# Front-end modulation and projection reorder, transposed D in the block inversion, and interleaved last expert loads

A Trainium2 kernel in raw Bass, reviewed for correctness before it was run.

## The reference

~~~python
import math
import jax, jax.numpy as jnp
from jax import lax
import numpy as np
D_MODEL = 1024
BATCH = 1
SEQ = 512
DEPTH = 1
HEAD_DIM = 64
ATTN_HEADS = 8
ATTN_KV_HEADS = 2
ATTN_WIDTH = ATTN_HEADS * HEAD_DIM
KV_WIDTH = ATTN_KV_HEADS * HEAD_DIM
WINDOW = 128
BLOCK = 128
RWKV_HEADS = 8
RWKV_WIDTH = RWKV_HEADS * HEAD_DIM
MIX_WIDTH = ATTN_WIDTH + RWKV_WIDTH
DECAY_LORA = 64
ICLR_LORA = 64
GATE_LORA = 128
ATTN_COLS = ATTN_WIDTH + 2 * KV_WIDTH
RWKV_COLS = 3 * RWKV_WIDTH + DECAY_LORA + ICLR_LORA + GATE_LORA
IN_COLS = ATTN_COLS + RWKV_COLS
PEER_HEADS = 8
PEER_NKEYS = 128
PEER_EXPERTS = PEER_NKEYS * PEER_NKEYS
PEER_QDIM = 256
PEER_HALF = PEER_QDIM // 2
PEER_TOPK = 16
PEER_CHUNK = 128
LN_EPS = 1e-5
GN_EPS = 64e-5
kernel_name = 'hymba_swa_sink_rwkv7_peer_deepnorm_adaln'
def _layer_norm(x, g, b):
    xf = x.astype(jnp.float32)
    mu = jnp.mean(xf, axis=-1, keepdims=True)
    var = jnp.mean(jnp.square(xf - mu), axis=-1, keepdims=True)
    return ((xf - mu) * lax.rsqrt(var + LN_EPS)).astype(x.dtype) * g + b
def _sliding_window_sink_attention(q, k, v, sink):
    B, S, H, Dh = q.shape
    KV = k.shape[2]
    G = H // KV
    NB = S // BLOCK
    qb = q.reshape(B, NB, BLOCK, KV, G, Dh)
    kb = k.reshape(B, NB, BLOCK, KV, Dh)
    vb = v.reshape(B, NB, BLOCK, KV, Dh)
    prev = lambda t: jnp.concatenate([jnp.zeros_like(t[:, :1]), t[:, :-1]], axis=1)
    kw = jnp.concatenate([prev(kb), kb], axis=2)
    vw = jnp.concatenate([prev(vb), vb], axis=2)
    s = jnp.einsum('bnqkgd,bnjkd->bnkgqj', qb, kw).astype(jnp.float32) * (Dh ** -0.5)
    qpos = jnp.arange(BLOCK)[:, None] + BLOCK
    kpos = jnp.arange(2 * BLOCK)[None, :]
    dist = qpos - kpos
    allowed = (dist >= 0) & (dist < WINDOW)
    valid = (jnp.arange(NB)[:, None] * BLOCK - BLOCK + kpos) >= 0
    mask = allowed[None, :, :] & valid[:, None, :]
    s = jnp.where(mask[None, :, None, None, :, :], s, -jnp.inf)
    sink_l = sink.astype(jnp.float32).reshape(KV, G)[None, None, :, :, None, None]
    m = jnp.maximum(jnp.max(s, axis=-1, keepdims=True), sink_l)
    p = jnp.exp(s - m)
    p = p / (jnp.sum(p, axis=-1, keepdims=True) + jnp.exp(sink_l - m))
    o = jnp.einsum('bnkgqj,bnjkd->bnqkgd', p.astype(v.dtype), vw)
    return o.reshape(B, S, H * Dh)
def _rwkv7_time_mix(p, mu, w0, w2, a0, a2, g2, k_k, k_a, r_k, lnx_g, lnx_b):
    B, S, _ = p.shape
    p_prev = jnp.pad(p, ((0, 0), (1, 0), (0, 0)))[:, :-1]
    p = p + (p_prev - p) * mu
    o0 = RWKV_WIDTH
    r = p[..., 0:o0]
    k = p[..., o0:2 * o0]
    v = p[..., 2 * o0:3 * o0]
    wd = p[..., 3 * o0:3 * o0 + DECAY_LORA]
    ad = p[..., 3 * o0 + DECAY_LORA:3 * o0 + DECAY_LORA + ICLR_LORA]
    gd = p[..., 3 * o0 + DECAY_LORA + ICLR_LORA:]
    w_log = -jax.nn.softplus(-(w0 + jnp.tanh(wd) @ w2)) - 0.5
    decay = jnp.exp(-jnp.exp(w_log.astype(jnp.float32)))
    a = jax.nn.sigmoid(a0 + ad @ a2)
    g = jax.nn.sigmoid(gd) @ g2
    hs = lambda t: t.reshape(B, S, RWKV_HEADS, HEAD_DIM)
    r, k, v, a, decay = hs(r), hs(k), hs(v), hs(a), hs(decay)
    kk = hs(k.reshape(B, S, RWKV_WIDTH) * k_k).astype(jnp.float32)
    kk = kk * lax.rsqrt(jnp.maximum(jnp.sum(kk * kk, axis=-1, keepdims=True), 1e-24))
    k = k * (1.0 + (a - 1.0) * hs(jnp.broadcast_to(k_a, (B, S, RWKV_WIDTH))))
    f32 = jnp.float32
    tm = lambda t: jnp.moveaxis(t.astype(f32), 1, 0)
    xs = (tm(r), tm(decay), tm(k), tm(v), tm(-kk), tm(kk * a.astype(f32)))
    def step(state, inp):
        r_t, w_t, k_t, v_t, na_t, b_t = inp
        sa = jnp.einsum('bhvk,bhk->bhv', state, na_t)
        state = state * w_t[:, :, None, :] + sa[..., None] * b_t[:, :, None, :] + v_t[..., None] * k_t[:, :, None, :]
        return state, jnp.einsum('bhvk,bhk->bhv', state, r_t)
    state0 = jnp.zeros((B, RWKV_HEADS, HEAD_DIM, HEAD_DIM), f32)
    _, ys = lax.scan(step, state0, xs)
    y = jnp.moveaxis(ys, 0, 1)
    mean = jnp.mean(y, axis=-1, keepdims=True)
    var = jnp.mean(jnp.square(y - mean), axis=-1, keepdims=True)
    y = ((y - mean) * lax.rsqrt(var + GN_EPS)).reshape(B, S, RWKV_WIDTH).astype(p.dtype) * lnx_g + lnx_b
    bonus = jnp.sum(r * k * r_k, axis=-1, keepdims=True) * v
    return (y + bonus.reshape(B, S, RWKV_WIDTH)) * g
def _peer(h, wq, subkeys, U, V):
    B, S, D = h.shape
    T = B * S
    hf = h.reshape(T, D)
    q = (hf @ wq).reshape(T, PEER_HEADS, 2, PEER_HALF)
    s = jnp.einsum('thcd,hcnd->thcn', q, subkeys).astype(jnp.float32)
    sv, si = lax.top_k(s, PEER_TOPK)
    cand = sv[:, :, 0, :, None] + sv[:, :, 1, None, :]
    cidx = si[:, :, 0, :, None] * PEER_NKEYS + si[:, :, 1, None, :]
    fv, fpos = lax.top_k(cand.reshape(T, PEER_HEADS, PEER_TOPK * PEER_TOPK), PEER_TOPK)
    fidx = jnp.take_along_axis(cidx.reshape(T, PEER_HEADS, PEER_TOPK * PEER_TOPK), fpos, axis=-1)
    gates = jax.nn.softmax(fv, axis=-1).astype(h.dtype)
    def chunk(args):
        xc, ic, gc = args
        u = jnp.take(U, ic, axis=0)
        act = jax.nn.gelu(jnp.einsum('chkd,cd->chk', u, xc), approximate=False)
        vv = jnp.take(V, ic, axis=0)
        return jnp.einsum('chk,chkd->cd', gc * act, vv)
    nc = T // PEER_CHUNK
    y = lax.map(chunk, (hf.reshape(nc, PEER_CHUNK, D),
                        fidx.reshape(nc, PEER_CHUNK, PEER_HEADS, PEER_TOPK),
                        gates.reshape(nc, PEER_CHUNK, PEER_HEADS, PEER_TOPK)))
    return y.reshape(B, S, D)
def setup_inputs(seed: int = 0) -> dict:
    key = jax.random.key(seed)
    ks = jax.random.split(key, 32)
    L, D = DEPTH, D_MODEL
    beta = (8.0 * DEPTH) ** -0.25
    nrm = lambda i, shape, sc: jax.random.normal(ks[i], shape, jnp.float32) * sc
    uni = lambda i, shape, lo, hi: jax.random.uniform(ks[i], shape, jnp.float32, lo, hi)
    return {
        'x': nrm(0, (BATCH, SEQ, D), 1.0),
        'c': nrm(1, (BATCH, D), 1.0),
        'ada_w': nrm(2, (L, D, 6 * D), 0.5 * D ** -0.5),
        'ada_b': nrm(3, (L, 6 * D), 0.02),
        'w_in': nrm(4, (L, D, IN_COLS), D ** -0.5),
        'attn_sink': nrm(5, (L, ATTN_HEADS), 1.0),
        'shift_mu': uni(6, (L, RWKV_COLS), 0.0, 1.0),
        'decay_w0': uni(7, (L, RWKV_WIDTH), -6.0, 1.0),
        'decay_w2': nrm(8, (L, DECAY_LORA, RWKV_WIDTH), 0.5 * DECAY_LORA ** -0.5),
        'iclr_a0': nrm(9, (L, RWKV_WIDTH), 0.5),
        'iclr_a2': nrm(10, (L, ICLR_LORA, RWKV_WIDTH), 0.5 * ICLR_LORA ** -0.5),
        'gate_g2': nrm(11, (L, GATE_LORA, RWKV_WIDTH), GATE_LORA ** -0.5),
        'k_k': 0.85 + nrm(12, (L, RWKV_WIDTH), 0.05),
        'k_a': 1.0 + nrm(13, (L, RWKV_WIDTH), 0.05),
        'r_k': nrm(14, (L, RWKV_HEADS, HEAD_DIM), 0.1),
        'lnx_g': 1.0 + nrm(15, (L, RWKV_WIDTH), 0.05),
        'lnx_b': nrm(16, (L, RWKV_WIDTH), 0.02),
        'w_out': nrm(17, (L, MIX_WIDTH, D), beta * MIX_WIDTH ** -0.5),
        'ln1_g': 1.0 + nrm(18, (L, D), 0.05),
        'ln1_b': nrm(19, (L, D), 0.02),
        'peer_wq': nrm(20, (L, D, PEER_HEADS * PEER_QDIM), D ** -0.5),
        'peer_subkeys': nrm(21, (L, PEER_HEADS, 2, PEER_NKEYS, PEER_HALF), PEER_HALF ** -0.5),
        'peer_u': nrm(22, (L, PEER_EXPERTS, D), D ** -0.5),
        'peer_v': nrm(23, (L, PEER_EXPERTS, D), beta),
        'ln2_g': 1.0 + nrm(24, (L, D), 0.05),
        'ln2_b': nrm(25, (L, D), 0.02),
    }
def reference(x, c, ada_w, ada_b, w_in, attn_sink, shift_mu, decay_w0, decay_w2, iclr_a0, iclr_a2,
              gate_g2, k_k, k_a, r_k, lnx_g, lnx_b, w_out, ln1_g, ln1_b, peer_wq, peer_subkeys,
              peer_u, peer_v, ln2_g, ln2_b):
    B, S, D = x.shape
    alpha = (2.0 * DEPTH) ** 0.25
    cs = jax.nn.silu(c)
    for l in range(DEPTH):
        mod = cs @ ada_w[l] + ada_b[l]
        sh1, sc1, gt1, sh2, sc2, gt2 = [m[:, None, :] for m in jnp.split(mod, 6, axis=-1)]
        h = x * (1.0 + sc1) + sh1
        proj = h @ w_in[l]
        q = proj[..., :ATTN_WIDTH].reshape(B, S, ATTN_HEADS, HEAD_DIM)
        k = proj[..., ATTN_WIDTH:ATTN_WIDTH + KV_WIDTH].reshape(B, S, ATTN_KV_HEADS, HEAD_DIM)
        v = proj[..., ATTN_WIDTH + KV_WIDTH:ATTN_COLS].reshape(B, S, ATTN_KV_HEADS, HEAD_DIM)
        y_attn = _sliding_window_sink_attention(q, k, v, attn_sink[l])
        y_rwkv = _rwkv7_time_mix(proj[..., ATTN_COLS:], shift_mu[l], decay_w0[l], decay_w2[l], iclr_a0[l],
                                 iclr_a2[l], gate_g2[l], k_k[l], k_a[l], r_k[l], lnx_g[l], lnx_b[l])
        y = jnp.concatenate([y_attn, y_rwkv], axis=-1) @ w_out[l]
        x = _layer_norm(alpha * x + gt1 * y, ln1_g[l], ln1_b[l])
        h = x * (1.0 + sc2) + sh2
        y = _peer(h, peer_wq[l], peer_subkeys[l], peer_u[l], peer_v[l])
        x = _layer_norm(alpha * x + gt2 * y, ln2_g[l], ln2_b[l])
    return x
_drawn_inputs = setup_inputs
def setup_inputs(seed=0):
    import zlib
    import numpy as np
    out = dict(_drawn_inputs(seed))
    spreads = {}
    factors = {'ada_b': 3.45,
     'attn_sink': 21.866,
     'decay_w2': 8.0,
     'iclr_a0': 3.979,
     'iclr_a2': 3.739,
     'k_k': 31.046,
     'k_a': 7.782,
     'r_k': 2.736,
     'lnx_g': 8.0,
     'lnx_b': 41.765,
     'ln2_b': 2.812}
    for name, (base, spread) in spreads.items():
        noise = np.random.default_rng([zlib.crc32(name.encode()), seed]).standard_normal(out[name].shape)
        drawn = base * np.exp(spread * noise) if base else spread * noise
        out[name] = __import__('jax').numpy.asarray(drawn.astype(out[name].dtype))
    for name, factor in factors.items():
        out[name] = (out[name] * factor).astype(out[name].dtype)
    return out
~~~

## The kernel before

This version passed the check below.

Parts that the change does not touch are left out, as marked.

~~~python
import concourse.bass as bass
from concourse import mybir
from contextlib import ExitStack
import math
D = 1024
T = 512
P = 128
KD = D // P
NT = T // P
HD = 64
HEADS = 8
PAIRS = HEADS // 2
ATTN_COLS = 768
RW_TILES = 14
CH = 64
NKEYS = 128
TOPK = 16
START = 8
LV = 6
GROUPS = NKEYS // 4
TD = T - P
BLOCKS = 16
TB = TD // BLOCKS
STEPS = TB // 4
ROUTED = 8
SETTLED = 2
SPREAD = ROUTED + SETTLED
LN_EPS = 1e-5
GN_EPS = 64e-5
ALPHA = 2.0 ** 0.25
KAPPA = math.exp(-0.5)
NEG = -1.0e30
# ... lines 33 to 35 left out
ALU = mybir.AluOpType
ACT = mybir.ActivationFunctionType
AX = mybir.AxisListType
R_C, R_ADAB, R_MU, R_W0, R_A0, R_KK, R_KA, R_RK, R_LXG, R_LXB = 0, 8, 56, 70, 74, 78, 82, 86, 90, 94
N_ROWS = 98
# ... lines 41 to 60 left out
def hybrid_layer(nc, x, c, ada_w, ada_b, w_in, attn_sink, shift_mu, decay_w0, decay_w2, iclr_a0, iclr_a2,
# ... lines 62 to 64 left out
    with ctx:
        held, phase = [], [1]
        starters = (nc.sync, nc.scalar, nc.vector, nc.gpsimd, nc.tensor)
        def sem(name):
            held.append(nc.alloc_semaphore(f"{name}_{phase[0]}"))
            starters[len(held) % len(starters)].sem_inc(held[-1], START)
            return held[-1]
        def bare(name):
            held.append(nc.alloc_semaphore(f"{name}_{phase[0]}"))
# ... lines 74 to 79 left out
        def keep(name, shape, dt=F32):
            return ctx.enter_context(nc.sbuf_tensor(name, shape, dt))
        bank = ctx.enter_context(nc.psum_tensor("bank", [P, 8 * 512], F32))
# ... lines 83 to 89 left out
        x1_kept = nc.dram_tensor("x1_kept", [NT, P, D], F32, kind="Internal").ap()
        gates = nc.dram_tensor("gates", [P, GROUPS, BLOCKS, 4 * TB], F32, kind="Internal").ap()
        scored = nc.dram_tensor("scored", [NKEYS, P, TD], F32, kind="Internal").ap()
# ... lines 93 to 95 left out
        def mk(name, shape, dt=F32):
            return mix.enter_context(nc.sbuf_tensor(name, shape, dt))
# ... lines 98 to 101 left out
        PK = late.enter_context(nc.sbuf_tensor("PK", [P, 4 + RW_TILES, T], F32, side="right"))
        wo = [PK[:, 2 * k:2 * k + 2, :].rearrange("p a t -> p (a t)") for k in range(KD)]
        KN, PM = PK[:, 0:4, :], PK[:, 4:, :]
        yT = wide
        SW = yT[:, 0:4, :]
        CS = yT[:, 4:8, :]
        AI = mk("AI", [P, PAIRS, T])
        GG = mk("GG", [P, PAIRS, T])
        BO = mk("BO", [P, PAIRS, T])
        PL = mk("PL", [P, PAIRS, T // CH])
# ... lines 112 to 137 left out
        wq = [asked.enter_context(nc.sbuf_tensor(f"wq{c}", [P, KD, P], F32)) for c in range(2)]
        sk = [asked.enter_context(nc.sbuf_tensor(f"sk{c}", [P, P], F32)) for c in range(2)]
# ... lines 140 to 144 left out
def emit_projections(nc, banks, sem, v):
# ... lines 146 to 153 left out
    with ctx:
        def sb(name, shape, dt=F32):
            return ctx.enter_context(nc.sbuf_tensor(name, shape, dt))
# ... lines 157 to 169 left out
        PD = sb("PD", [P, PAIRS, T])
# ... lines 171 to 205 left out
        RWKV = [12, 13] + list(range(12))
        V_TILE = len(RWKV)
        Q_TILE = V_TILE + 1
        K_TILE = Q_TILE + 4
        TILES = K_TILE + 2
# ... lines 211 to 213 left out
        def _(sp):
# ... lines 215 to 229 left out
            def weights(j):
                if j >= 2:
                    sp.wait_ge(wtl_up, START + j - 1)
                if j >= K_TILE:
                    n = j - K_TILE
# ... lines 235 to 335 left out
        def _(act):
# ... lines 337 to 346 left out
            def rounded(j):
                act.wait_ge(wt_in[j % 2], START + 16 * (j // 2 + 1) + (16 if j >= K_TILE else 0))
                if j >= 3:
                    act.wait_ge(proj_up, START + j - 2)
                act.activation(wth[j % 3][:, :, :], wt[j % 2][:, :, :], ACT.Copy).then_inc(wth_up, 1)
            def high(k):
                act.wait_ge(h_up, START + k + 1)
                act.activation(hi[:, k, :], hT[:, k, :], ACT.Copy).then_inc(hi_up, 1)
            def evacuated(j):
                act.wait_ge(proj_up, START + j + 1)
                src = slots[j % 3][:, :]
                if j < V_TILE:
# ... lines 359 to 363 left out
                elif j < K_TILE:
                    act.activation(qT[:, j - Q_TILE, :], src, ACT.Copy, scale=HD ** -0.5).then_inc(proj_scaled, 1)
                else:
                    act.activation(kT[:, j - K_TILE, P:], src, ACT.Copy).then_inc(proj_scaled, 1)
            def gates_of(p):
                for i, (dst, row) in enumerate(((SW, R_W0), (AI, R_A0), (GG, None))):
# ... lines 370 to 372 left out
                    if row is None:
                        act.activation(dst[:, p, :], src, ACT.Copy).then_inc(z_used, 1)
                    else:
                        act.activation(dst[:, p, :], src, ACT.Sigmoid, bias=par[:, row + p:row + p + 1])\
                            .then_inc(z_used, 1)
# ... lines 378 to 399 left out
                    act.wait_ge(csm_up, START + PAIRS)
                    act.activation(SW[:, :, :], SW[:, :, :], ACT.Exp, scale=-KAPPA).then_inc(exp_up, 1)
                    act.wait_ge(exp_up, START + 1)
                    act.activation(CS[:, :, :], CS[:, :, :], ACT.Exp, scale=KAPPA).then_inc(exp_up, 1)
                elif j == 15:
                    act.wait_ge(ss_max, START + 1)
                    act.activation(norms, norms, ACT.Sqrt).then_inc(ss_root, 1)
                elif j == 17:
                    act.wait_ge(vt_up, START + 1)
                    act.activation(vtok[:, 1:, :], banks[2][:, :].rearrange("p (t n) -> p t n", t=NT), ACT.Copy)
        @block.tensor
        def _(pe):
            pe.wait_ge(rows_in, START + 160)
            pe.wait_ge(consts, START + 1)
            pe.transpose(banks[7][:, 0:N_ROWS], rows[0:N_ROWS, :], ident[0:N_ROWS, 0:N_ROWS]).then_inc(rows_up, 1)
            for t in range(NT):
                pe.wait_ge(x_in[t], START + 32)
                for h in range(2):
                    n = 2 * t + h
                    if n >= 4:
                        pe.wait_ge(xt_used, START + n - 3)
                    for k in range(4):
                        last = pe.transpose(banks[2 + n % 4][:, k * P:(k + 1) * P], xin[t][h][:, k * P:(k + 1) * P],
                                            ident[:, :])
                    last.then_inc(xt_up, 1)
            def columns(n):
                m, half = pieces[n]
                at = column[m] + 4 * half
                pe.wait_ge(ada_summed, START + n + 1)
                for j in range(4):
                    last = pe.matmul(banks[6][:, at + j:at + j + 1], asum[n % 2][:, j * P:(j + 1) * P], ones[:, 0:1],
# ... lines 431 to 433 left out
                pe.wait_ge(ada_summed, START + n + 1)
                pe.wait_ge(z_used, START + 12)
                pe.matmul(banks[2 + n % 2][:, :], ones[:, :], asum[n % 2][:, :], start=True, stop=True)\
                    .then_inc(ada_used, 1)
            def project(j):
                s, out = j % 3, slots[j % 3][:, :]
                pe.wait_ge(wth_up, START + j + 1)
                if j == 2:
                    pe.wait_ge(par_up, START + 1)
                if j >= 3:
                    pe.wait_ge(proj_mixed if j - 3 < V_TILE else proj_scaled, START + j - 2)
                for k in range(KD):
                    if j == 0:
                        pe.wait_ge(hi_up, START + k + 1)
                    pe.matmul(out, wth[s][:, k, :], hi[:, k, :], start=(k == 0), stop=False)
                for k in range(KD):
                    if j == 0:
                        pe.wait_ge(lo_up, START + k + 1)
                    pe.matmul(out, wth[s][:, k, :], lo[:, k, :], start=False, stop=False)
                pe.wait_ge(wtl_up, START + j + 1)
                for k in range(KD):
                    last = pe.matmul(out, wtl[s][:, k, :], hi[:, k, :], start=False, stop=(k == KD - 1))
                last.then_inc(proj_up, 1)
            def lora(p):
                if p == 0:
                    pe.wait_ge(lora_in, START + 48)
                    pe.wait_ge(lora_act, START + 2)
                cols = slice(p * P, (p + 1) * P)
                for i, (w, r) in enumerate(((w2a2[0:64, cols], PM[0:64, 12, :]), (w2a2[64:128, cols], PM[64:128, 12, :]),
                                            (g2[:, cols], PM[:, 13, :]))):
                    n = 3 * p + i
                    if n >= 3:
                        pe.wait_ge(z_used, START + n - 2)
                    pe.matmul(banks[2 + n % 3][:, :], w, r, start=True, stop=True).then_inc(z_up, 1)
            def squares(p):
                if p == 0:
                    pe.wait_ge(consts, START + 5)
                    pe.wait_ge(of_head_up, START + PAIRS)
# ... lines 472 to 477 left out
                    pe.wait_ge(of_head_up, START + PAIRS + 1)
                    pe.wait_ge(norms_up, START + 1)
                if p >= 2:
                    pe.wait_ge(nk_up, START + 2 * p - 3)
                pe.matmul(banks[3 + 2 * (p % 2)][:, :], of_head[:, p * P:(p + 1) * P], norms, start=True, stop=True)\
                    .then_inc(norm_up, 1)
            def bonus(p):
                pe.wait_ge(rks_up, START + p + 1)
                pe.wait_ge(ss_max, START + 1)
                pe.wait_ge(nk_up, START + 2 * (PAIRS - 1) + 1)
                if p >= 2:
                    pe.wait_ge(bo_up, START + p - 1)
                pe.matmul(banks[4 + p % 2][:, :], diag2[:, :], tmp[2 + p % 2][:, :], start=True, stop=True)\
                    .then_inc(bsum_up, 1)
            pe.wait_ge(consts, START + 6)
            for n in range(4):
                columns(n)
            for j in range(TILES):
                project(j)
                if 3 <= j < 3 + PAIRS:
                    lora(j - 3)
                if j in (2, 4, 6, 8):
                    columns(j // 2 + 3)
                elif j in (10, 12):
                    gate_row(j // 2 + 3)
                elif j in (13, 14):
                    squares(2 * (j - 13))
                    squares(2 * (j - 13) + 1)
                elif j == 16:
                    pe.wait_ge(proj_scaled, START + V_TILE + 1)
                    pe.wait_ge(gate_used, START + 2)
                    for t in range(NT):
                        last = pe.transpose(banks[2][:, t * P:(t + 1) * P], vT[:, t * P:(t + 1) * P], ident[:, :])
                    last.then_inc(vt_up, 1)
                    norm_rows(0)
# ... lines 513 to 522 left out
        def _(dve):
# ... lines 524 to 529 left out
            dve.wait_ge(silu_up, START + 3)
            def summed(n):
                b = homes[n]
                if n >= 2:
                    dve.wait_ge(ada_used, START + n - 1)
                for k in range(KD):
# ... lines 536 to 538 left out
                    if k == 0:
                        ins = dve.tensor_scalar(asum[n % 2][:, :], src, cs, None, ALU.mult)
                    else:
                        ins = dve.scalar_tensor_tensor(out=asum[n % 2][:, :], in0=src, scalar=cs,
                                                       in1=asum[n % 2][:, :], op0=ALU.mult, op1=ALU.add)
                    if k < KD - 1:
                        step(ins)
                    else:
                        ins.then_inc(ada_summed, 1)
            def modulated(half):
# ... lines 549 to 556 left out
                for k in range(4 * half, 4 * half + 4):
                    dve.tensor_scalar(hT[:, k, :], hT[:, k, :], mod[:, 8 + k:9 + k], mod[:, k:k + 1],
                                      ALU.mult, ALU.add).then_inc(h_up, 1)
            def low(k):
                dve.wait_ge(hi_up, START + k + 1)
                dve.tensor_tensor(lo[:, k, :], hT[:, k, :], hi[:, k, :].bitcast(F32), ALU.subtract).then_inc(lo_up, 1)
            def remainder(j):
                dve.wait_ge(wth_up, START + j + 1)
                if j >= 3:
                    dve.wait_ge(proj_up, START + j - 2)
                dve.tensor_tensor(wtl[j % 3][:, :, :], wt[j % 2][:, :, :], wth[j % 3][:, :, :].bitcast(F32), ALU.subtract)\
                    .then_inc(wtl_up, 1)
            def mixed(j):
                n = RWKV[j]
# ... lines 571 to 605 left out
            def bonus_out(p):
                dve.wait_ge(bsum_up, START + p + 1)
                dve.tensor_tensor(BO[:, p, :], banks[4 + p % 2][:, :], PM[:, 8 + p, :], ALU.mult).then_inc(bo_up, 1)
            def normalised(p):
                dve.wait_ge(norm_up, START + p + 1)
                dve.scalar_tensor_tensor(out=KN[:, p, :], in0=KN[:, p, :], scalar=-1.0, in1=banks[3 + 2 * (p % 2)][:, :],
                                         op0=ALU.mult, op1=ALU.mult).then_inc(nk_up, 1)
                dve.wait_ge(nk_up, START + 2 * p + 1)
                dve.scalar_tensor_tensor(out=AI[:, p, :], in0=KN[:, p, :], scalar=-1.0, in1=AI[:, p, :],
                                         op0=ALU.mult, op1=ALU.mult).then_inc(nk_up, 1)
                dve.wait_ge(nk_up, START + 2 * p + 2)
                dve.wait_ge(exp_up, START + 3)
                dve.tensor_tensor(KN[:, p, :], KN[:, p, :], SW[:, p, :], ALU.mult)
            summed(0)
            summed(1)
            modulated(0)
            for k in range(4):
                low(k)
            summed(2)
            summed(3)
            modulated(1)
            remainder(0)
            for k in range(4, KD):
                low(k)
            remainder(1)
            remainder(2)
            for j in range(TILES):
                if j in (0, 2, 4, 6, 8):
                    summed(j // 2 + 4)
                if 5 <= j < 5 + PAIRS:
                    scanned(j - 5)
                if j == 9:
                    for p in range(3):
                        keyed(p)
                elif j == 10:
                    keyed(3)
                    summed(9)
                elif j in (11, 12):
                    updated(2 * (j - 11))
# ... lines 645 to 680 left out
def emit_mixing(nc, banks, sem, v):
    w_out, wo = v["w_out"], v["wo"]
    (ident, par, diag2, qT, kT, vtok, PK, AI, GG, BO, PL, yT, masks, lvl, window, mean2, sinks) = (
        v[n] for n in ("ident", "par", "diag2", "qT", "kT", "vtok", "PK", "AI", "GG", "BO", "PL", "yT",
                       "masks", "lvl", "window", "mean2", "sinks"))
    ctx = ExitStack()
    with ctx:
        def sb(name, shape, dt=F32):
            return ctx.enter_context(nc.sbuf_tensor(name, shape, dt))
        BHs, KHs = (sb(n, [P, 4, P]) for n in ("BHs", "KHs"))
        RH = sb("RH", [P, 2, HEADS, HD])
        VT = sb("VT", [P, HEADS * HD])
        BH, KH = (sb(n, [P, 2, 4, P]) for n in ("BH", "KH"))
        BM, KM = (sb(n, [P, HEADS, 2, P]) for n in ("BM", "KM"))
        PT = sb("PT", [P, HEADS, 2, P])
        NL = [[PT[:, 4 * g + 2 * b:4 * g + 2 * b + 2, :, :].rearrange("p a b c -> p (a b) c") for b in range(2)]
              for g in range(2)]
        DD, DT, XX = ([sb(f"{n}{g}", [P, 4, P]) for g in range(2)] for n in ("DD", "DT", "XX"))
        WW = sb("WW", [P, 2, HEADS, HD])
        QT = sb("QT", [P, 4, P])
        GT, HS = (sb(n, [P, 2, 4, P]) for n in ("GT", "HS"))
        dPL = sb("dPL", [P, 2, 4, P])
        S = [sb(f"S{c}", [P, 4, P]) for c in range(2)]
        Y, Yc, Yq, Yv = (sb(n, [P, 4, P]) for n in ("Y", "Yc", "Yq", "Yv"))
        SC = sb("SC", [P, HEADS, 2 * P])
        mx, nm, es, rs = (sb(n, [P, HEADS]) for n in ("mx", "nm", "es", "rs"))
        ON = sb("ON", [P, HEADS * HD])
# ... lines 708 to 722 left out
        def cols(n):
            return slice(n * P, n * P + P)
        def four(ap):
            return ap.rearrange("p (a b) -> p a b", a=4)
        R, K, VV = PK[:, 4:8], PK[:, 8:12], PK[:, 12:16]
# ... lines 728 to 736 left out
        def _(pool):
# ... lines 738 to 749 left out
            for n in range(NT):
                now, before = waits(pool, n)
                for l in range(1, LV):
                    for g in range(2):
                        if l == 1:
# ... lines 755 to 764 left out
                for c in range(2):
                    pool.tensor_tensor(dPL[:, c, :, :], ident[:, :].unsqueeze(1).broadcast_to([P, 4, P]),
                                       PL[:, :, 2 * n + c:2 * n + c + 1].broadcast_to([P, 4, P]), ALU.mult)\
                        .then_inc(ev["dpl"], 1)
# ... lines 769 to 771 left out
        def _(act):
            def turned_rows(n):
                now, before = waits(act, n)
                if n:
                    now("ot", 0)
                    act.activation(yT[:, 0:4, cols(n - 1)], four(banks[6][:, :]), ACT.Copy).then_inc(ev["otc"], 1)
                now("tr", 1)
                before("st")
# ... lines 780 to 788 left out
            def halves(dst, b, name):
                for c in range(2):
                    act.activation(dst[:, c, :, :], four(banks[b][:, :]), ACT.Copy,
                                   scale=diag2[:, CH * c:CH * c + 1]).then_inc(ev[name], 1)
            def squares(n):
# ... lines 794 to 813 left out
                act.activation(PT[:, 2 * j:2 * j + 2, :, :].rearrange("p h k q -> p (h k q)"),
                               banks[(2, 3, 6, 7)[j]][:, :], ACT.Copy).then_inc(ev["ptc"], 1)
            between = {3: (0, 1), 4: (2, 3, 4)}
            for n in range(NT):
                now, before = waits(act, n)
                turned_rows(n)
                for g in range(2):
                    now("dd0", g + 1)
                    act.activation(DD[g][:, :, :], four(banks[g][:, :]), ACT.Copy).then_inc(ev["dd0c"], 1)
                now("tr", 4)
                halves(KH, 7, "trK")
                for l in range(1, LV):
                    if l == LV - 1:
                        expected(n, (5, 6, 7))
                    for g in range(2):
                        if l < LV - 1:
                            now("d", 2 * (l - 1) + g + 1)
                            act.activation(DD[g][:, :, :], four(banks[2 + g][:, :]), ACT.Copy)\
                                .then_inc(ev["dc"], 1)
                        now("t", 2 * (l - 1) + g + 1)
                        act.activation(DT[g][:, :, :], four(banks[6 + g][:, :]), ACT.Copy).then_inc(ev["tc"], 1)
                    if l == 1 and n:
                        root(n - 1)
                    if l == 2:
                        act.activation(warm[:, n:n + 1], ident[:, 0:1], ACT.Exp)
                    expected(n, between.get(l, ()))
                now("x0")
                act.activation(RH[:, 1, :, :].rearrange("p h d -> p (h d)"), banks[4][:, :], ACT.Copy)\
                    .then_inc(ev["x0c"], 1)
                copied(n, 0)
                copied(n, 1)
                for g in range(2):
                    now("w", g + 1)
                    act.activation(WW[:, :, 4 * g:4 * g + 4, :],
                                   banks[g][:, :].rearrange("p (h u d) -> p u h d", u=2, d=HD), ACT.Copy)\
                        .then_inc(ev["wc"], 1)
                copied(n, 2)
# ... lines 851 to 853 left out
                before("mc")
                act.activation(Y[:, :, :], four(banks[4][:, :]), ACT.Copy).then_inc(ev["yc"], 1)
            n = NT - 1
            now, before = waits(act, n)
            squares(n)
            root(n)
            now("ot")
            act.activation(yT[:, 0:4, cols(n)], four(banks[6][:, :]), ACT.Copy).then_inc(ev["otc"], 1)
        @block.tensor
        def _(pe):
            def grams(src, n, first, name):
                for e in range(2):
                    for j in range(2):
                        p = 2 * (first // 2) + j
                        rows = slice(64 * e, 64 * e + 64)
                        last = pe.matmul(banks[(0 if name == "gramB" else 2) + first + e][:, 256 * j:256 * j + 256],
                                         src[rows, p, cols(n)], PK[rows, p:p + 5:4, cols(n)], start=True, stop=True)
                    last.then_inc(ev[name], 1)
            def turned(src, b):
                for p in range(4):
                    last = pe.transpose(banks[b][:, p * P:(p + 1) * P], src[p], ident[:, :])
                last.then_inc(ev["tr"], 1)
            def means(n):
# ... lines 877 to 886 left out
            def attended(n):
# ... lines 888 to 890 left out
                for p in range(4):
                    last = pe.transpose(banks[6][:, p * P:(p + 1) * P], ON[:, p * P:(p + 1) * P], ident[:, :])
                last.then_inc(ev["ot"], 1)
            def scores(n, g):
                now, before = waits(pe, n)
                if g == 0:
                    now("maskK", 4)
                else:
                    now("scm", 2)
                for e in range(2):
# ... lines 901 to 905 left out
            def shares(n, j):
                now, before = waits(pe, n)
                now("ex", (3, 5, 8, 10)[j])
                for h in (2 * j, 2 * j + 1):
                    for k in range(2):
                        last = pe.transpose(banks[(2, 3, 6, 7)[j]][:, (h % 2) * 256 + k * P:(h % 2) * 256 + (k + 1) * P],
                                            SC[:, h, k * P:(k + 1) * P], ident[:, :])
                last.then_inc(ev["pt"], 1)
            def values(n, heads):
# ... lines 915 to 923 left out
            for n in range(NT):
# ... lines 925 to 943 left out
                for g in range(2):
                    now("dt0", g + 1)
                    for h in range(4):
                        last = pe.transpose(banks[g][:, h * P:(h + 1) * P], DT[g][:, h, :], ident[:, :])
                    last.then_inc(ev["dd0"], 1)
                for l in range(1, LV):
                    for g in range(2):
                        now("nl", 2 * (l - 1) + g + 1)
                        if l == 1:
                            now("dd0c", g + 1)
                        else:
                            now("dc", 2 * (l - 2) + g + 1)
                        for h in range(4):
                            last = pe.matmul(banks[g][:, h * P:(h + 1) * P], NL[g][l % 2][:, h, :],
                                             DD[g][:, h, :], start=True, stop=True)
                        last.then_inc(ev["xx"], 1)
                    if l == 1:
                        before("vac")
                        turned([KHs[:, p, :] for p in range(4)], 7)
                    for g in range(2):
                        now("xxc", 2 * (l - 1) + g + 1)
                        if l == 1:
                            now("maskK", 2)
                            now(("trB", "trK")[g], 2)
                        else:
                            now("tc", 2 * (l - 2) + g + 1)
                        if l < LV - 1:
                            for h in range(4):
                                last = pe.matmul(banks[2 + g][:, h * P:(h + 1) * P], DT[g][:, h, :],
                                                 XX[g][:, h, :], start=True, stop=True)
                            last.then_inc(ev["d"], 1)
                        for h in range(4):
                            last = pe.matmul(banks[6 + g][:, h * P:(h + 1) * P], XX[g][:, h, :],
                                             DT[g][:, h, :], start=True, stop=True)
                        last.then_inc(ev["t"], 1)
                    if l <= 2:
                        scores(n, l - 1)
                now("scm", 4)
                for h in range(HEADS):
                    last = pe.matmul(banks[4][:, h * HD:(h + 1) * HD], KM[:, h, 0, :],
                                     VT[:, h * HD:(h + 1) * HD], start=True, stop=True)
                last.then_inc(ev["x0"], 1)
                shares(n, 0)
                shares(n, 1)
                now("x0c")
                now("tc", 10)
                for g in range(2):
                    for h in range(4):
                        last = pe.matmul(banks[g][:, h * P:(h + 1) * P], DT[g][:, h, :],
                                         RH[:, :, 4 * g + h, :], start=True, stop=True)
                    last.then_inc(ev["w"], 1)
# ... lines 995 to 1001 left out
                for c in range(2):
# ... lines 1003 to 1008 left out
                    for p in range(4):
                        pe.matmul(banks[6 + c][:, p * P:(p + 1) * P], BH[:, c, p, :],
                                  WW[:, 1, 2 * p:2 * p + 2, :], start=True, stop=False)
                        last = pe.matmul(banks[6 + c][:, p * P:(p + 1) * P], KH[:, c, p, :],
                                         VT[:, p * P:(p + 1) * P], start=False, stop=True)
                    last.then_inc(ev["h"], 1)
                for e in range(2):
                    for p in range(4):
                        h = 2 * p + e
                        o = banks[4][64 * e:64 * e + 64, p * P:(p + 1) * P]
                        pe.matmul(o, WW[:, 1, h, :], BM[:, h, 1, :], start=(p == 0), stop=False,
                                  skip_group_check=True)
                        pe.matmul(o, VT[:, h * HD:(h + 1) * HD], KM[:, h, 1, :], start=False, stop=False,
                                  skip_group_check=True)
                now("qtc")
                pe.wait_ge(ev["ready"], START + 1)
                for c in range(2):
                    if c == 0:
                        before("stc")
                    else:
                        now("stc", 1)
                    for p in range(4):
                        o = banks[4][:, p * P + CH * c:p * P + CH * c + CH]
                        last = pe.matmul(o, S[c][:, p, :], QT[:, p, CH * c:CH * c + CH], start=False, stop=True,
                                         skip_group_check=True)
                    if c == 1:
# ... lines 1035 to 1045 left out
        def _(dve):
            step = stepper(dve, Tally(p_dve))
            def mask(n, bank, dst, name, g, e):
                now, before = waits(dve, n)
                now("gramB" if name == "maskB" else "gramK", 2 * g + e + 1)
                dve.tensor_tensor(dst[:, 4 * g + e:4 * g + e + 3:2, :, :].rearrange("p h u t -> p h (u t)"),
                                  banks[bank][:, :].rearrange("p (h u) -> p h u", h=2),
# ... lines 1053 to 1069 left out
            def variances(n):
                now, before = waits(dve, n)
                now("va")
                dve.tensor_scalar(Yv[:, :, :], four(banks[7][:, :]), GN_EPS, None, ALU.add).then_inc(ev["vac"], 1)
            def normed(n):
                now, before = waits(dve, n)
# ... lines 1076 to 1186 left out
def subkey_rows(peer_subkeys):
    return peer_subkeys[0].rearrange("h c n d -> n (h c) d")
def expert_rows(experts):
    return experts[0].rearrange("(i j) d -> i j d", j=NKEYS)
def emit_mix_out(nc, banks, sem, v):
# ... lines 1192 to 1198 left out
    with ctx:
        def sb(name, shape, dt=F32):
            return ctx.enter_context(nc.sbuf_tensor(name, shape, dt))
# ... lines 1202 to 1332 left out
class ExpertScores:
    def __init__(self, sem, banks, ident, hh, hl, peer_u, urows, uraw, uh, ul, act_out, scored):
        self.banks, self.ident, self.hh, self.hl = banks, ident, hh, hl
        self.u, self.uraw, self.uh, self.ul, self.out, self.scored = urows, uraw, uh, ul, act_out, scored
# ... lines 1337 to 1407 left out
PICKED = HEADS * TOPK
# ... lines 1409 to 1447 left out
def emit_experts(nc, bank, banks, sem, v):
# ... lines 1449 to 1456 left out
    with ctx:
        def rt(name, shape, dt=F32):
            return routing.enter_context(nc.sbuf_tensor(name, shape, dt))
        FV, IS, JS = (rt(n, [P, NT, HEADS, TOPK]) for n in ("FV", "IS", "JS"))
        skT = [rt(f"skT{c}", [P, P]) for c in range(2)]
        q2 = [rt(f"q2{c}", [P, T]) for c in range(2)]
        SS = rt("SS", [P, 8, 8, NKEYS])
# ... lines 1464 to 1481 left out
        def sb(name, shape, dt=F32):
            return ctx.enter_context(nc.sbuf_tensor(name, shape, dt))
# ... lines 1484 to 1495 left out
        SLOTS = 3
        turned = [m.rearrange("p u n -> p (u n)") for m in (last3[:, 0:3, :], last3[:, 4:7, :], st2[:, 0:3, :])]
        OI = [SS[:, 3, 0:4, :], SS[:, 3, 4:8, :], st2[:, 4:8, :]]
        OJ = [SS[:, 7, 0:4, :], SS[:, 7, 4:8, :], q2[0][:, :].rearrange("p (t n) -> p t n", t=4)]
# ... lines 1500 to 1522 left out
        CLEAR = SPREAD + BLOCKS
        LAST = GROUPS - 1
        def steps_of(s):
            return ((0, 1), (2,), (3, 4), (5,))[s]
        ORDER = (3, 0, 1, 2)
        LATER = 3 * BLOCKS
        SECOND = LATER + 4 * (LAST - CLEAR)
# ... lines 1530 to 1532 left out
        def _(sp):
            wv, kv = query_weights(peer_wq), subkey_rows(peer_subkeys)
            def experts(i, s):
                scores.load(sp, i, s)
                scores.store(sp, i, s - 1) if s else None
            with sp.Fori(0, ROUTED) as i:
                nxt = (i + 1) % HEADS
# ... lines 1540 to 1545 left out
                for s in range(4):
                    experts(i, s)
                scores.store(sp, i, 3)
            with sp.Fori(ROUTED, SPREAD) as i:
                for s in range(4):
                    experts(i, s)
                scores.store(sp, i, 3)
            with sp.Fori(0, BLOCKS // 2) as b:
                for o in range(2):
                    i = 2 * b + (SPREAD + o)
                    for s in range(4):
                        experts(i, s)
                    sp.wait_ge(staged, START + 2 * STEPS * b + STEPS * (o + 1))
                    sp.dma_start(gates[:, :, bass.ds(2 * b + o, 1), :].rearrange("p g o n -> p g (o n)"),
# ... lines 1560 to 1565 left out
                sp.dma_start(act_in[:, s, :], scored[bass.ds(4 * g + s, 1), :, :].rearrange("o p t -> p (o t)"))\
                    .then_inc(ai_in[s], 16)
            def load_gates(q, g):
                sp.dma_start(gt[q][:, :, :, :].rearrange("p b j t -> p (b j t)"),
                             gates[:, bass.ds(g, 1), :, :].rearrange("p o b n -> p (o b n)")).then_inc(g_in[q], 16)
            with sp.Fori(CLEAR, LAST - 1) as i:
                for s in range(4):
                    experts(i, s)
                scores.store(sp, i, 3)
            for c in range(2):
                sp.wait_ge(wq_in[c], START + 16 * HEADS)
                sp.wait_ge(sk_in[c], START + 16 * HEADS)
                sp.wait_ge(sent[c], START + 16 * (BLOCKS // 2))
            load_gates(0, 0)
            for s in range(4):
                sp.wait_ge(scores.a_sent[s], START + 16)
                load_act(s, 0)
                load_v(s, 0)
            for s in range(4):
                experts(LAST - 1, s)
            scores.store(sp, LAST - 1, 3)
            load_gates(1, 1)
            for s in range(4):
                scores.store(sp, LAST, s)
            def following(g, q, more):
                for s in range(4):
                    sp.wait_ge(vl_up, START + 4 * g + (s + 1))
                    load_v(s, g + 1)
                    sp.wait_ge(w_up, START + 4 * g + (s + 1))
                    load_act(s, g + 1)
                if more:
                    load_gates(q, g + 2)
            for s in range(4):
                sp.wait_ge(scores.a_sent[s], START + 16 * GROUPS)
            following(0, 0, True)
# ... lines 1601 to 1604 left out
            with sp.Fori(0, GROUPS // 2 - 2) as p:
                following(2 * p + 1, 1, True)
                following(2 * p + 2, 0, True)
            following(LAST - 2, 1, True)
            following(LAST - 1, 0, False)
            sp.dma_start(lg, ln2_g.rearrange("o n -> (o n)").partition_broadcast(P)).then_inc(ln_in, 16)
            for u, t in enumerate(ORDER):
# ... lines 1612 to 1615 left out
        def _(pool):
# ... lines 1617 to 1646 left out
            pool.wait_ge(scores.ul_up, START + 4 * SPREAD + 1)
            for i in range(LAST - CLEAR):
                fetched(0, 4, LATER + 4 * i, 3 if i == 0 else 4)
            for g in range(1, LAST):
                fetched(2 * ((g - 1) % 2), 2, SECOND + 2 * (g - 1), 4)
        @block.tensor
        def _(pe):
            def following(i, s):
                if s < 3:
                    scores.turn(pe, i, s + 1)
                else:
                    scores.turn(pe, i + 1, 0)
            scores.turn(pe, 0, 0)
            for j in range(2):
                for k in range(4):
                    last = pe.transpose(banks[4 + j][:, k * P:(k + 1) * P], h2[:, 4 * j + k, TD:], ident[:, :])
                last.then_inc(ht_up, 1)
            pe.wait_ge(ht_out, START + 2)
            with pe.Fori(0, ROUTED) as i:
                for c in range(2):
# ... lines 1667 to 1677 left out
                    pe.wait_ge(k_out, START + 2 * i + c)
                    pe.transpose(banks[6][:, c * P:(c + 1) * P], sk[c][:, :], ident[:, :]).then_inc(k_up, 1)
                following(i, 0)
                for c in range(2):
# ... lines 1682 to 2037 left out
_INS = ["x", "c", "ada_w", "ada_b", "w_in", "attn_sink", "shift_mu", "decay_w0", "decay_w2", "iclr_a0", "iclr_a2",
        "gate_g2", "k_k", "k_a", "r_k", "lnx_g", "lnx_b", "w_out", "ln1_g", "ln1_b", "peer_wq", "peer_subkeys",
        "peer_u", "peer_v", "ln2_g", "ln2_b"]
def kernel(**inputs):
# ... lines 2042 to 2046 left out
    for name in _INS:
        a = np.ascontiguousarray(inputs[name])
        arrays["in_" + name] = a
        args.append(nc.dram_tensor("in_" + name, a.shape, mybir.dt.from_np(a.dtype), kind="ExternalInput").ap())
    args.append(nc.dram_tensor("out_x", (1, T, D), F32, kind="ExternalOutput").ap())
# ... lines 2052 to 2055 left out
~~~

## The change

The change shortens waits at three points. In the projections, the first modulation column sums run before the token transposes. A third weighted sum is prepared before the first half of the modulation, and tile 0 takes its weight remainders before its row remainders. In the mixing phase, the next D block comes from transposing the already copied DT instead of from a second matmul. At the end of expert scoring, the last U loads are interleaved with the first activation and V loads so that scoring is not held behind them.

~~~diff
--- before.py
+++ after.py
@@ -411,9 +411,9 @@
         def _(pe):
             pe.wait_ge(rows_in, START + 160)
             pe.wait_ge(consts, START + 1)
             pe.transpose(banks[7][:, 0:N_ROWS], rows[0:N_ROWS, :], ident[0:N_ROWS, 0:N_ROWS]).then_inc(rows_up, 1)
-            for t in range(NT):
+            def rows_turned(t):
                 pe.wait_ge(x_in[t], START + 32)
                 for h in range(2):
                     n = 2 * t + h
                     if n >= 4:
@@ -445,16 +445,25 @@
                 for k in range(KD):
                     if j == 0:
                         pe.wait_ge(hi_up, START + k + 1)
                     pe.matmul(out, wth[s][:, k, :], hi[:, k, :], start=(k == 0), stop=False)
-                for k in range(KD):
-                    if j == 0:
-                        pe.wait_ge(lo_up, START + k + 1)
-                    pe.matmul(out, wth[s][:, k, :], lo[:, k, :], start=False, stop=False)
-                pe.wait_ge(wtl_up, START + j + 1)
-                for k in range(KD):
-                    last = pe.matmul(out, wtl[s][:, k, :], hi[:, k, :], start=False, stop=(k == KD - 1))
-                last.then_inc(proj_up, 1)
+                def weights_low(stop):
+                    pe.wait_ge(wtl_up, START + j + 1)
+                    for k in range(KD):
+                        last = pe.matmul(out, wtl[s][:, k, :], hi[:, k, :], start=False, stop=stop and k == KD - 1)
+                    return last
+                def rows_low(stop):
+                    for k in range(KD):
+                        if j == 0:
+                            pe.wait_ge(lo_up, START + k + 1)
+                        last = pe.matmul(out, wth[s][:, k, :], lo[:, k, :], start=False, stop=stop and k == KD - 1)
+                    return last
+                if j == 0:
+                    weights_low(False)
+                    rows_low(True).then_inc(proj_up, 1)
+                else:
+                    rows_low(False)
+                    weights_low(True).then_inc(proj_up, 1)
             def lora(p):
                 if p == 0:
                     pe.wait_ge(lora_in, START + 48)
                     pe.wait_ge(lora_act, START + 2)
@@ -489,10 +498,15 @@
                     pe.wait_ge(bo_up, START + p - 1)
                 pe.matmul(banks[4 + p % 2][:, :], diag2[:, :], tmp[2 + p % 2][:, :], start=True, stop=True)\
                     .then_inc(bsum_up, 1)
             pe.wait_ge(consts, START + 6)
-            for n in range(4):
-                columns(n)
+            columns(0)
+            for t in range(NT):
+                rows_turned(t)
+                if t == 1:
+                    columns(1)
+            columns(2)
+            columns(3)
             for j in range(TILES):
                 project(j)
                 if 3 <= j < 3 + PAIRS:
                     lora(j - 3)
@@ -617,16 +631,14 @@
                 dve.wait_ge(exp_up, START + 3)
                 dve.tensor_tensor(KN[:, p, :], KN[:, p, :], SW[:, p, :], ALU.mult)
             summed(0)
             summed(1)
+            summed(2)
             modulated(0)
-            for k in range(4):
-                low(k)
-            summed(2)
             summed(3)
             modulated(1)
             remainder(0)
-            for k in range(4, KD):
+            for k in range(KD):
                 low(k)
             remainder(1)
             remainder(2)
             for j in range(TILES):
@@ -825,14 +837,13 @@
                 for l in range(1, LV):
                     if l == LV - 1:
                         expected(n, (5, 6, 7))
                     for g in range(2):
-                        if l < LV - 1:
-                            now("d", 2 * (l - 1) + g + 1)
-                            act.activation(DD[g][:, :, :], four(banks[2 + g][:, :]), ACT.Copy)\
-                                .then_inc(ev["dc"], 1)
                         now("t", 2 * (l - 1) + g + 1)
                         act.activation(DT[g][:, :, :], four(banks[6 + g][:, :]), ACT.Copy).then_inc(ev["tc"], 1)
+                    for g in range(2 if l < LV - 1 else 0):
+                        now("d", 2 * (l - 1) + g + 1)
+                        act.activation(DD[g][:, :, :], four(banks[2 + g][:, :]), ACT.Copy).then_inc(ev["dc"], 1)
                     if l == 1 and n:
                         root(n - 1)
                     if l == 2:
                         act.activation(warm[:, n:n + 1], ident[:, 0:1], ACT.Exp)
@@ -966,17 +977,18 @@
                             now("maskK", 2)
                             now(("trB", "trK")[g], 2)
                         else:
                             now("tc", 2 * (l - 2) + g + 1)
-                        if l < LV - 1:
-                            for h in range(4):
-                                last = pe.matmul(banks[2 + g][:, h * P:(h + 1) * P], DT[g][:, h, :],
-                                                 XX[g][:, h, :], start=True, stop=True)
-                            last.then_inc(ev["d"], 1)
                         for h in range(4):
                             last = pe.matmul(banks[6 + g][:, h * P:(h + 1) * P], XX[g][:, h, :],
                                              DT[g][:, h, :], start=True, stop=True)
                         last.then_inc(ev["t"], 1)
+                    if l < LV - 1:
+                        for g in range(2):
+                            now("tc", 2 * (l - 1) + g + 1)
+                            for h in range(4):
+                                last = pe.transpose(banks[2 + g][:, h * P:(h + 1) * P], DT[g][:, h, :], ident[:, :])
+                            last.then_inc(ev["d"], 1)
                     if l <= 2:
                         scores(n, l - 1)
                 now("scm", 4)
                 for h in range(HEADS):
@@ -1577,13 +1589,12 @@
                 sp.wait_ge(sk_in[c], START + 16 * HEADS)
                 sp.wait_ge(sent[c], START + 16 * (BLOCKS // 2))
             load_gates(0, 0)
             for s in range(4):
+                experts(LAST - 1, s)
                 sp.wait_ge(scores.a_sent[s], START + 16)
                 load_act(s, 0)
                 load_v(s, 0)
-            for s in range(4):
-                experts(LAST - 1, s)
             scores.store(sp, LAST - 1, 3)
             load_gates(1, 1)
             for s in range(4):
                 scores.store(sp, LAST, s)
~~~

## The check

The check is the build for the chip, then a run in the instruction-level simulator with its race detector on. The run must end, and the outputs must be finite and agree with the reference within bounds. The ways it can end:

A. it passes
B. a data race: two accesses to the same memory (SBUF, PSUM or DRAM) that nothing orders, a PSUM bank conflict among them
C. a semaphore race: a wait that different increments can meet, or an increment or clear that is not ordered with a wait and can change what the wait sees
D. deadlock or hang: instructions wait on each other for ever, whether the build finds the cycle, the simulator stops, or the run times out
E. NaN or inf turns up in an output or on the way
F. wrong values: finite, but they differ from the reference by more than the check allows
G. a read of memory that was never written or still holds another tile's data, or an access out of bounds
H. the build refuses the kernel: no space, an operand or instruction that the hardware rules do not allow, or a check of the builder such as low-precision accumulation
I. the chip stops the program with an error

## The review, before the run

**Bank 6, modulation columns (least trusted).** `columns(n)` writes `banks[6][:, at + j:at + j + 1]`. Its visible waits are `ada_summed, START + n + 1` and nothing that speaks of a reader.

`modulated(0)` must turn pieces 0 and 1 of bank 6 into `mod`. Its body is partly left out, but no other visible place could produce `mod`.

Before the change, the DVE ran `summed(0), summed(1), modulated(0), low.., summed(2)`. The third `ada_summed` increment therefore came after bank 6 had been read. That program order was the only thing holding `columns(2)` behind the read.

Now `summed(2)` precedes `modulated(0)`, and `ada_summed` reaches START+3 before the read begins. Between `columns(1)` and `columns(2)`, PE runs `rows_turned(2)` and `rows_turned(3)`. These wait on `x_in[2]`, `x_in[3]` and `xt_used` up to START+4. `xt_used` counts evacuations of the x transposes. The old PE order needed START+4 before `columns(0)` could run, so it cannot depend on `modulated(0)`.

Nothing therefore orders the PE write of piece 2 against the read of pieces 0 and 1. The columns are disjoint, but the bank and partitions are the same. The Trainium skill's PSUM page says that two engines on one bank and quadrant collide even at disjoint columns. The timing is also tight: the end of `summed(2)` can release both sides at once. If ACT were the reader of bank 6, the lost edge would be the same.

`columns(3)` is behind `summed(3)`, which follows `modulated(0)`, so only `columns(2)` is exposed. `columns(4)` still follows `modulated(1)` through `summed(4)`.

**PE order at the start.** `columns(0)` before `rows_turned` needs `summed(0)`, which needs `silu_up` START+3. A cycle arises only if ACT or DVE evacuates x before the silu steps; those lines are hidden. This is a smaller deadlock risk.

**asum.** `summed(2)` waits `ada_used` START+1, set by `columns(0)`. `summed(3)` waits START+2. Both are safe.

**project(0).** `weights_low` waits `wtl_up` START+1. `remainder(0)` now precedes every `low`, so there is no cycle. `start` is on the first hi matmul and `stop` is on the last matmul of either order. `proj_up` still rises once per tile, after all reads of `wth` and `wtl`.

**D by transpose.** The old D was DTᵀ·XX and the new DT is XXᵀ·DT, so D is exactly the transpose of the new DT.
- `now("tc", 2 * (l - 1) + g + 1)` is the copy made from this level's `t`, so the transpose reads the new DT.
- `d` and `dc` still rise twice per level for l = 1 to 4. ACT takes t0, t1, d0, d1, which matches PE.
- DT is overwritten only after the next level's `t`, later in PE order than the transpose. DD is overwritten after `d`, hence after `xx`.
- Banks 2 and 3 are free: `maskK` 2 covers the grams at l = 1, and `xx` waits `dc` at later levels. At l = 5, `dc` 7 and 8 come before `shares` writes those banks.
- ACT's `expected` and `root` calls need no PE work behind the new wait, as far as is visible.

**Last expert loads.** For each s, `experts(LAST - 1, s)` issues the load and the store of s-1. The stores counted on `a_sent[s]` before its wait are the same set as before. V loads only move later, so their buffers are no less free. A cycle would need a compute engine to want all V slots before releasing U slots; that code is hidden, and the risk is small.

**Build, shapes, numerics.** The transposes have the shapes and fp32 type already used for `dd0`. No allocation is added. Changing the summation order of tile 0 is harmless.

Chances: A 19%, B 63%, C 2%, D 11%, E 1%, F 2%, G 1%, H 1%, I 0%.

Forecast: B

## The result

The version failed with a data race.

~~~text
PsumBankConflict: PSUM bank conflict (core 0): PE WRITE(bank) and the earlier DVE READ(bank) both use PSUM bank 6, partitions 0-31, and nothing orders them: the earlier instruction is DVE instruction #27 and engine PE is only synchronized with DVE instructions through #26. Two engines may not access one 2048-byte PSUM bank within the same 32-partition quadrant at the same time, reads included and whether or not their bytes overlap (here partitions 0-127 on DVE and 0-127 on PE): the bank is one single-ported RAM per partition and the hardware does not arbitrate. On trn2 the NEFF runs to completion and NRT reports TRAINIUM_NC_ERROR_TYPE_PSUM_COLLISION (NRT_EXEC_COMPLETED_WITH_ERR, code 1004), a colliding read can return corrupted data and a colliding Activation or DVE write is mostly dropped; measured for every pairing of a PE write, an Activation read or write and a DVE read or write in one block, clean across quadrants and across banks. Order the two with a semaphore wait, or put them on different banks. (neuron-cc's scheduler fences such pairs, in a pass concourse does not run; Tile serializes the accesses to each PSUM bank.)
Prior Instruction I-1331 : DVE TensorTensor wait:S[ada_used_1]>=10 out=[dt.float32@mod_set:[[32, 128], [8, 2], [1, 4]]] in=[dt.float32@bank_set+3072:[[4096, 128], [8, 2], [1, 4]], dt.float32@par_set+8:[[98, 128], [8, 2], [1, 4]]] op=AluOpType.add  update:S[cols_used_1]++1
Current Instruction I-589 :  PE Matmult wait:S[ada_summed_1]>=11 out=[dt.float32@bank_set+3076:[[4096, 128], [1, 1]]] in=[dt.float32@ones_set:[[128, 128], [1, 1]], dt.float32@asum0_set:[[512, 128], [1, 128]]] start_tensor_calc=True stop_tensor_calc=True tile_size=(128, 128) tile_position=(0, 0) 
~~~

## The repair

A later version passed the same check. Against the failing version:

~~~diff
--- before.py
+++ after.py
@@ -498,18 +498,19 @@
                     pe.wait_ge(bo_up, START + p - 1)
                 pe.matmul(banks[4 + p % 2][:, :], diag2[:, :], tmp[2 + p % 2][:, :], start=True, stop=True)\
                     .then_inc(bsum_up, 1)
             pe.wait_ge(consts, START + 6)
             columns(0)
             for t in range(NT):
                 rows_turned(t)
                 if t == 1:
                     columns(1)
+            pe.wait_ge(cols_used, START + 1)
             columns(2)
             columns(3)
             for j in range(TILES):
                 project(j)
                 if 3 <= j < 3 + PAIRS:
                     lora(j - 3)
                 if j in (2, 4, 6, 8):
                     columns(j // 2 + 3)
                 elif j in (10, 12):
~~~

## Why

**The fault** is the new place of one DVE call. The order was `summed(0)`, `summed(1)`, `modulated(0)`, four `low(k)`, `summed(2)`. It became `summed(0)`, `summed(1)`, `summed(2)`, `modulated(0)`.

The message names both sides.

- **The write.** The PE Matmult waits `ada_summed_1` >= 11. With `START = 8` that is START+3, so `pe.wait_ge(ada_summed, START + n + 1)` has n = 2. The instruction belongs to `columns(2)`, which also fits its input `asum0`, from `asum[n % 2]`. It writes element 3076, which is 6 * 512 + 4: column 4 of bank 6.
- **The read.** The DVE TensorTensor waits `ada_used_1` >= 10, or START+2, the increment of `columns(1)`. It adds two groups of four columns, 0-3 and 8-11 of bank 6, to `par` from offset 8, which is `R_ADAB`, and writes `mod`. This is the evacuation in `modulated(0)`. It increments `cols_used_1`.

The columns are disjoint, but the bank and the partitions are the same.

Before the change, PE needed no wait of its own. The third `ada_summed` increment came from the last instruction of `summed(2)`, and the DVE reached it only after `modulated(0)`. A semaphore meaning "sums are ready" also said "bank 6 has been read".

After the move, the third increment precedes the read. The tool's numbers agree. PE is synchronized with DVE through #26, and the read is #27, the next DVE instruction. Three calls of `summed` make 3 * 8 = 24 instructions, so #26 fits the last of `summed(2)` if the count starts at 1 and two DVE instructions come before them; those lines are left out.

On PE, `rows_turned(2)` and `rows_turned(3)` stand between `columns(1)` and `columns(2)`. They wait on `x_in` and `xt_used`, and by the tool's count neither carries an order past #26.

**The repair** adds one line before `columns(2)`: `pe.wait_ge(cols_used, START + 1)`. The read itself carries that increment. It is taken to be the first one: the DVE runs `modulated(1)` later, and no printed line of the kernel shows another increment, though the lines that use `cols_used` are left out. On that reading the wait is met only when the read has completed, and the repaired version passed a check that also reports a wait that different increments can meet. This is a cure: it creates the missing edge and hides nothing from the checker.

It closes no cycle. In PE order, `columns(1)` precedes the new wait. In DVE order, `modulated(0)` follows `summed(2)`. The DVE read waits for `columns(1)`, which PE has already issued, and `summed(2)` needs only START+1 of `ada_used`, from `columns(0)`. The early `summed(2)` is kept.

`columns(3)` needs no wait of its own. It takes `ada_summed` START+4 from `summed(3)`, which follows `modulated(0)` on the DVE. `columns(4)` likewise stays behind `summed(4)` and so behind `modulated(1)`.

**Unrelated lines.** The repaired version passed with everything else unchanged: the split of `rows_turned`, `columns(0)` and `columns(1)` moved forward, the order of tile 0 in `project`, the later `low` calls, D by transpose, and the interleaved expert loads. None of them is at fault. Moving `summed(2)` back behind `modulated(0)` should also restore the order; not run.

**Not settled:** how close in time the two accesses come, whether any value would have changed, and whether the reorder saves time.

## On a chip

It would do harm on a chip whenever the two accesses meet in time: the Trainium skill's page on PSUM reports that a matmul write and a VectorE access on one bank and quadrant raise PSUM_COLLISION (status 1004) even at disjoint columns, and that a colliding read mostly returns wrong data, which here would enter `mod` and then `hT`. How often they would meet in this kernel is not shown, because the checker objects to the missing order rather than to a measured overlap.

## The review in hindsight

The review was right, on the letter and the place. The deciding step was to ask what had ordered the read of bank 6 before the change: "The third `ada_summed` increment therefore came after bank 6 had been read." It then saw that the moved `summed(2)` makes that increment precede the read, and it checked that the transposes between `columns(1)` and `columns(2)` bring no other edge. It correctly limited the exposure to `columns(2)`.

That the DVE reads bank 6 inside `modulated(0)` was an inference, since that body is left out; the message confirms it. The two deadlock risks that the review named, `columns(0)` running before the transposes and the interleaved expert loads, did not come true: the repaired version keeps both and passed.

## What to carry to other kernels

When a producer call is moved ahead of a consumer call on one engine, list every wait on the producer's semaphore and ask what else its old position implied, in particular that a bank had already been read. Between two engines, check PSUM by bank and quadrant, not by column: one engine's write to column 4 conflicts with another's read of columns 0-3 and 8-11 of the same bank and quadrant when nothing orders the two. If the lost order was a write after a read, one cure is to wait on an increment carried by the last reading instruction itself; check that no other increment can meet that wait.
